# A change to a kernel

A Trainium2 kernel in Tile for eight cores. Each change is traced through the code before it is run; then its result is given, and at the end why.

## The inputs

From the reference program:

~~~python
D_MODEL = 1024
BATCH = 1
SEQ = 512
DEPTH = 2
GRID_W = 64
NA_HEADS = 8
NA_HEAD_DIM = 64
NA_WIN_ROWS = 8
NA_WIN_COLS = 16
NA_W = NA_HEADS * NA_HEAD_DIM
RET_HEADS = 4
RET_QK_DIM = 128
RET_V_DIM = 256
RET_CHUNK = 128
RET_QK_W = RET_HEADS * RET_QK_DIM
RET_V_W = RET_HEADS * RET_V_DIM
ROPE_BASE = 10000.0
IN_SIZES = (NA_W, NA_W, NA_W, RET_QK_W, RET_QK_W, RET_V_W, RET_V_W, D_MODEL, D_MODEL)
IN_SPLITS = tuple(int(s) for s in np.cumsum(IN_SIZES)[:-1])
D_IN = int(sum(IN_SIZES))
D_FF = 2816
CONV_W = 3
PLE_DIM = 256
LN_EPS = 1e-5
GN_EPS = 1e-6
DEEPNORM_ALPHA = (2.0 * DEPTH) ** 0.25
DEEPNORM_BETA = (8.0 * DEPTH) ** -0.25
kernel_name = "hybrid_na2d_retention_deepnorm_encoder"
_drawn_inputs = setup_float32
def setup_float32(seed: int = 0) -> dict:
    key = jax.random.key(0)
    ks = jax.random.split(key, 20)
    f32 = jnp.float32
    nrm = lambda k, shape: jax.random.normal(k, shape, f32)
    beta = DEEPNORM_BETA
    col_scale = np.ones((D_IN,), np.float32)
    col_scale[2 * NA_W:3 * NA_W] = beta
    v0 = 3 * NA_W + 2 * RET_QK_W
    col_scale[v0:v0 + RET_V_W] = beta
    gam = 1.0 - 2.0 ** (-5.0 - np.arange(RET_HEADS))
    base_logit = jnp.asarray(np.log(gam / (1.0 - gam)), f32)
    return {
        "x": nrm(ks[0], (BATCH, SEQ, D_MODEL)),
        "p": nrm(ks[1], (DEPTH, BATCH, SEQ, PLE_DIM)),
        "w_in": nrm(ks[2], (DEPTH, D_MODEL, D_IN)) * (D_MODEL ** -0.5) * jnp.asarray(col_scale),
        "na_rpb": 0.02 * nrm(ks[3], (DEPTH, NA_HEADS, 2 * NA_WIN_ROWS - 1, 2 * NA_WIN_COLS - 1)),
        "ret_decay_f": base_logit + 0.01 * nrm(ks[4], (DEPTH, RET_HEADS)),
        "ret_decay_b": base_logit + 0.01 * nrm(ks[5], (DEPTH, RET_HEADS)),
        "w_branch_a": nrm(ks[6], (DEPTH, NA_W, D_MODEL)) * (NA_W ** -0.5) * beta,
        "w_branch_b": nrm(ks[7], (DEPTH, RET_V_W, D_MODEL)) * (RET_V_W ** -0.5) * beta,
        "w_out": nrm(ks[8], (DEPTH, D_MODEL, D_MODEL)) * (D_MODEL ** -0.5) * beta,
        "ln1_g": 1.0 + 0.02 * nrm(ks[9], (DEPTH, D_MODEL)),
        "ln1_b": 0.02 * nrm(ks[10], (DEPTH, D_MODEL)),
        "w_up": nrm(ks[11], (DEPTH, D_MODEL, 2 * D_FF)) * (D_MODEL ** -0.5) * beta,
        "conv_w": nrm(ks[12], (DEPTH, CONV_W, 2 * D_FF)) * (CONV_W ** -0.5),
        "conv_b": 0.02 * nrm(ks[13], (DEPTH, 2 * D_FF)),
        "w_down": nrm(ks[14], (DEPTH, D_FF, D_MODEL)) * (D_FF ** -0.5) * beta,
        "w_ple_gate": nrm(ks[15], (DEPTH, D_MODEL, D_MODEL)) * (D_MODEL ** -0.5),
        "w_ple_proj": nrm(ks[16], (DEPTH, PLE_DIM, D_MODEL)) * (PLE_DIM ** -0.5) * beta,
        "ln2_g": 1.0 + 0.02 * nrm(ks[17], (DEPTH, D_MODEL)),
        "ln2_b": 0.02 * nrm(ks[18], (DEPTH, D_MODEL)),
    }
def setup_float32(seed=0):
    import zlib
    import numpy as np
    out = dict(_drawn_inputs(seed))
    spreads = {}
    factors = {'na_rpb': 54.139,
     'ret_decay_f': 22.664,
     'ret_decay_b': 22.888,
     'w_branch_a': 5.787,
     'conv_b': 8.0}
    for name, (base, spread) in spreads.items():
        noise = np.random.default_rng([zlib.crc32(name.encode()), seed]).standard_normal(out[name].shape)
        drawn = base * np.exp(spread * noise) if base else spread * noise
        out[name] = __import__('jax').numpy.asarray(drawn.astype(out[name].dtype))
    for name, factor in factors.items():
        out[name] = (out[name] * factor).astype(out[name].dtype)
    return out
def setup_inputs():
    return {k: jnp.asarray(v).astype(jnp.bfloat16) for k, v in setup_float32(0).items()}
~~~

## The kernel

This version passes the check below.

~~~python
import math
import numpy as np
import ml_dtypes
import concourse.bass as bass
import concourse.tile as tile
from concourse import mybir
BF = mybir.dt.bfloat16
F32 = mybir.dt.float32
ACT = mybir.ActivationFunctionType
ALU = mybir.AluOpType
AX = mybir.AxisListType
ET = mybir.EngineType
GROUPS = [list(range(8))]
ALPHA = (2.0 * 2) ** 0.25
FF = 352
FFC = ((0, 128), (128, 128), (256, 96))
LN_EPS, GN_EPS = 1e-5, 1e-6
NEG = -1e30
KEY0 = (0, 8, 24, 32)
LNX = "natural_log_exp_and_others"
def input_shard_spec():
    eight = ("core_a", "core_b", "hbm")
    return {
        "w_down": (None, eight, None),
        "w_ple_gate": (None, None, eight),
        "w_ple_proj": (None, None, eight),
        "na_rpb": (None, eight, None, None),
    }
def _tables():
    bf = ml_dtypes.bfloat16
    p = np.arange(128)
    ident = np.eye(128, dtype=np.float32)
    perm = (p[:, None] == (p[None, :] + 64) % 128).astype(np.float32)
    mean = np.full((128, 128), 1.0 / 256.0, np.float32)
    same = p[:, None] % 64 == p[None, :] % 64
    pair = np.where(same, 0.5, 0.0).astype(np.float32)
    diff = np.where(same, np.where(p[:, None] < 64, 0.5, -0.5), 0.0).astype(np.float32)
    inv = 10000.0 ** (-np.arange(64, dtype=np.float32) / np.float32(64))
    i = np.arange(512)
    pos = ((i // 8 % 8) * 64 + i // 64 * 8 + i % 8).astype(np.float32)
    ang = pos[None, :] * inv[p % 64][:, None]
    trig = np.stack([np.cos(ang), np.sin(ang) * np.where(p < 64, -1.0, 1.0)[:, None]], 1)
    u = np.arange(896)
    delta = (64 * (u // 8 % 8) + 8 * (u // 64) + u % 8 - 48)[None, :] - pos[:128][:, None]
    mask = np.zeros((128, 3, 32), np.float32)
    for v, t in enumerate((0, 1, 3)):
        c = (16 * t + 15 - p // 64 * 8 - p % 8)[:, None]
        kc = KEY0[t] + np.arange(32)[None, :]
        cs = np.clip(c - 8, 0, 48)
        mask[:, v, :] = np.where((kc >= cs) & (kc < cs + 16), 0.0, NEG)
    return (np.concatenate([ident, perm, mean, 8.0 * ident[::-1]], 1).astype(bf), np.concatenate([pair, diff, ident], 1), trig.astype(bf),
            delta.astype(np.float32), mask)
def kernel(tc, ins, outs):
    nc = tc.nc
    V, S, PE = nc.vector, nc.scalar, nc.tensor
    names = ("c_small", "c_pair", "c_trig", "c_delta", "c_mask")
    c_small, c_pair, c_trig, c_delta, c_mask = [
        nc.inline_tensor(a, name=n) for a, n in zip(_tables(), names)]
    dma = nc.sync.dma_start
    with tc.sbuf_pool(name="wt", bufs=1) as wp, tc.sbuf_pool(name="cst", bufs=1) as cp, \
            tc.sbuf_pool(name="act", bufs=1) as ap, tc.sbuf_pool(name="tmp", bufs=2) as tp, \
            tc.psum_pool(name="ps", bufs=8) as pp, \
            tc.manual_schedule(engines={ET.PE, ET.Activation, ET.DVE, ET.SP, ET.Pool}):
        def bank(name, shape=(128, 512), dt=F32):
            return pp.tile(list(shape), dt, name=name, tag="bank")
        S.preload_act_table_set(LNX)
        x = ins["x"]
        small = cp.tile([128, 512], BF, name="small")
        x_in = ap.tile([128, 4, 1024], BF, name="x_in", tag="r2a")
        for t in range(4):
            dma(out=x_in[:, t, :], in_=x[0, t * 128:t * 128 + 128, :])
            if t == 0:
                dma(out=small[:], in_=c_small[:, :])
        ident, perm, mean_m, flip = [small[:, i * 128:i * 128 + 128] for i in range(4)]
        pid = nc.sync.partition_id()
        head = pid // 2
        cb = cp.tile([128, 4], F32, name="cb")
        V.memset(cb[:, 0:1], LN_EPS)
        V.memset(cb[:, 1:2], GN_EPS)
        V.memset(cb[:, 2:3], -0.5 * math.log(128.0))
        W = [dict() for _ in range(2)]
        flight = []
        def hold(i, name):
            tc.add_manual_dep(i.ins, name, mybir.DependencyInfo(
                mybir.DependencyClass.Sync, mybir.DependencyReason.DATA), reason="pace loads")
        gate_on = []
        def paced(out, in_, depth=3):
            i = dma(out=out, in_=in_)
            if len(flight) >= depth:
                hold(i, flight[-depth])
            while gate_on:
                hold(i, gate_on.pop())
            flight.append(i.ins.name)
        def wtile(l, key, shape, tag=None):
            t = wp.tile(shape, BF, name=f"{key}{l}", tag=tag or f"{key}{l}")
            W[l][key] = t
            return t
        def kview(t):
            return t.rearrange("(k p) n -> p k n", p=128)
        def load_qk(l):
            wi = kview(ins["w_in"][l])
            t = wtile(l, "qk", [128, 8, 128])
            paced(t[:, :, 0:64], wi[:, :, bass.ds(pid * 64, 64)])
            paced(t[:, :, 64:128], wi[:, :, bass.ds(pid * 64 + 512, 64)])
        def load_r(l, which):
            wi = kview(ins["w_in"][l])
            if "r" not in W[l]:
                wtile(l, "r", [128, 8, 384])
            off = (head * 128 + 1536, head * 128 + 2048, pid * 128 + 3584)[which]
            paced(W[l]["r"][:, :, which * 128:which * 128 + 128], wi[:, :, bass.ds(off, 128)])
        def load_v(l):
            wi = kview(ins["w_in"][l])
            t = wtile(l, "v", [128, 8, 192])
            paced(t[:, :, 0:64], wi[:, :, bass.ds(pid * 64 + 1024, 64)])
            paced(t[:, :, 64:192], wi[:, :, bass.ds(pid * 128 + 2560, 128)])
        def load_gate(l):
            wi = kview(ins["w_in"][l])
            t = wtile(l, "gate", [128, 8, 256])
            for s in range(2):
                paced(t[:, :, s * 128:s * 128 + 128], wi[:, :, bass.ds(pid * 128 + 4608 + s * 1024, 128)])
        def load_a(l):
            t = wtile(l, "a", [128, 4, 1024], "a")
            for i in range(4):
                paced(t[:, i, :], kview(ins["w_branch_a"][l])[:, i, :])
        def load_sq(l, key, src):
            t = wtile(l, key, [128, 8, 1024], key)
            for k in range(8):
                paced(t[:, k, :], kview(ins[src][l])[:, k, :])
        def load_up(l):
            wu = kview(ins["w_up"][l])
            t = wtile(l, "up", [128, 8, 2 * FF], "up")
            for s in range(2):
                for i in range(2):
                    paced(t[:, 4 * i:4 * i + 4, s * FF:(s + 1) * FF], wu[:, 4 * i:4 * i + 4, bass.ds(pid * FF + s * 2816, FF)])
        def load_pg(l):
            t = wtile(l, "pg", [128, 8, 128])
            paced(t[:], kview(ins["w_ple_gate"][l]))
        def load_dn(l):
            t = wtile(l, "dn", [128, 3, 1024], "dn")
            for i, (o, n) in enumerate(FFC):
                paced(t[0:n, i, :], ins["w_down"][l][o:o + n, :])
        load_qk(0)
        pad = tc.dram_tile([1024], BF, name="pad")
        zero = cp.tile([1, 48], BF, name="zero")
        V.memset(zero[:], 0.0)
        dma(out=pad[16:978].rearrange("(l n) -> l n", l=2)[:, 0:465], in_=ins["na_rpb"].rearrange("l h a b -> l (h a b)"))
        pa = pad[:]
        dma(out=bass.AP(pa.tensor, pa.offset, [[1, 1], [481, 3], [1, 16]]), in_=zero[:].rearrange("p (a b) -> p a b", a=3))
        mask = cp.tile([128, 3, 32], F32, name="mask")
        dec = cp.tile([128, 2, 2], BF, name="dec")
        delta = ap.tile([128, 896], F32, name="delta", tag="r1")
        trig = cp.tile([128, 2, 512], BF, name="trig")
        pair = cp.tile([128, 384], F32, name="pair")
        xr = x[0].rearrange("(r c) f -> r c f", c=64)
        ident_f = pair[:, 256:384]
        x_own = cp.tile([128, 512], BF, name="x_own")
        load_r(0, 0)
        dma(out=mask[:], in_=c_mask[:, :, :])
        window = []
        for l in range(2):
            t = ap.tile([128, 272], BF, name=f"window{l}")
            for i in range(2):
                dma(out=t[64 * i:64 * i + 64, 0:265],
                    in_=bass.AP(pa.tensor, pa.offset + l * 481 + 8 * i, [[31, 8], [1, 8], [1, 265]]))
            window.append(t)
        dma(out=trig[:], in_=c_trig[:, :, :])
        load_r(0, 1)
        for i, nm in enumerate(("ret_decay_f", "ret_decay_b")):
            dma(out=dec[:, i, :], in_=ins[nm][:, bass.ds(head, 1)].rearrange("l o -> o l").partition_broadcast(128))
        dma(out=delta[:], in_=c_delta[:, :])
        load_v(0)
        load_r(0, 2)
        load_gate(0)
        for hf in range(2):
            dma(out=x_own[hf * 64:hf * 64 + 64, :], in_=xr[:, bass.ds(pid * 8, 8), hf * 512:hf * 512 + 512])
        dma(out=pair[:], in_=c_pair[:, :])
        load_a(0)
        grep = cp.tile([128, 4, 2, 512], BF, name="grep")
        def load_grep(i, nm):
            for hf in range(2):
                dma(out=grep[hf * 64:hf * 64 + 64, i, :, :],
                    in_=ins[nm][:, hf * 512:hf * 512 + 512].partition_broadcast(64))
        load_grep(0, "ln1_g")
        load_grep(1, "ln1_b")
        load_sq(0, "b", "w_branch_b")
        cwr = cp.tile([8, 2, FF], BF, name="cwr")
        p_in = ap.tile([128, 2, 4, 256], BF, name="p_in", tag="pin")
        wpp = cp.tile([128, 2, 2, 128], BF, name="wpp")
        def exchange(pairs, **pattern):
            with tc.collective(replica_groups=GROUPS, shared_outs=[o for o, _ in pairs], sems=len(pairs)) as cc:
                incs = [cc.remote_dma_broadcast_einops(o, i, remote_sem=s, **pattern)
                        for (o, i), s in zip(pairs, cc.sems)]
                for (o, _), s, inc in zip(pairs, cc.sems, incs):
                    cc.wait_inc(s, inc, acquire=[o])
        def warm(n):
            wb = bank("warm")
            for i in range(n):
                PE.matmul(wb[:, 0:384], ident, small[:], start=True, stop=True)
        def x_views(xT):
            views = [t[:].rearrange("p r (k t) -> p r k t", k=4) for t in xT]
            rows = [t[:].rearrange("p R (k r c) -> p k r R c", k=4, r=8) for t in xT]
            f = lambda k, a=0, n=8: views[(k % 4) // 2][:, a:a + n, (k // 4) * 2 + k % 2, :]
            f.rows = lambda k: rows[(k % 4) // 2][:, (k // 4) * 2 + k % 2, :, :, :]
            return f
        def gather_x(src):
            xo, xT = [], []
            for h in range(2):
                tr = bank("tr", (128, 2, 2, 64), BF)
                for jj in range(2):
                    j = 2 * h + jj
                    PE.transpose(tr[:, jj, :, :], src[:, j * 128:(j + 1) * 128], ident)
                t = ap.tile([128, 4, 64], BF, name=f"xo{h}", tag=f"xo{h}")
                (V.tensor_copy if h else S.copy)(
                    t[:].rearrange("p (h j) t -> p h j t", h=2), tr[:].rearrange("p j h t -> p h j t"))
                xo.append(t)
                xT.append(ap.tile([128, 8, 256], BF, name=f"xT{h}", tag=f"xT{h}"))
            exchange([(xT[h][:], xo[h][:].rearrange("p k t -> p (k t)")) for h in range(2)],
                     repeat="R p f -> S p R f")
            return x_views(xT)
        KORD = (0, 1, 4, 5, 2, 3, 6, 7)
        xT = [ap.tile([128, 8, 256], BF, name=f"xT{h}", tag=f"xT{h}") for h in range(2)]
        for t in range(4):
            for h in range(2):
                tr = bank("tr", (128, 4, 128), BF)
                for kk in range(4):
                    j = (kk // 2) * 4 + 2 * h + kk % 2
                    PE.transpose(tr[:, kk, :], x_in[:, t, j * 128:j * 128 + 128], ident)
                for i in range(2):
                    (V.tensor_copy if h else S.copy)(
                        xT[h][:].rearrange("p R (k r c) -> p k r R c", k=4, r=8)[:, :, 2 * t + i],
                        tr[:, :, 64 * i:64 * i + 64].rearrange("p k (R c) -> p k R c", R=8))
        xk = x_views(xT)
        bias_t = []
        def bias_table(l):
            be = cp.tile([128, 3, 4, 8, 8], BF, name=f"be{l}")
            wa = window[l][:]
            for v, u0 in enumerate((16, 8, 0)):
                V.tensor_tensor(
                    be[:, v], bass.AP(wa.tensor, wa.offset + u0, [wa.ap[0], [8, 4], [31, 8], [1, 8]]),
                    mask[:, v, :].rearrange("p (R c) -> p R c", R=4).unsqueeze(2).broadcast_to((128, 4, 8, 8)), op=ALU.add)
            bias_t.append(be)
        dec_t = []
        lg = cp.tile([128, 4], F32, name="lg")
        nlg = cp.tile([128, 2], F32, name="nlg")
        def decay_logs():
            sp = cp.tile([128, 4], F32, name="sp")
            decv = dec[:].rearrange("p a l -> p (a l)")
            S.activation(sp[:], decv, ACT.Abs)
            S.activation(sp[:], sp[:], ACT.Exp, scale=-1.0)
            S.activation(sp[:], sp[:], ACT.Ln, bias=1.0)
            V.tensor_scalar(lg[:], decv, 0.0, None, ALU.min)
            V.tensor_tensor(lg[:], lg[:], sp[:], op=ALU.subtract)
            V.tensor_scalar(nlg[:], lg[:, 2:4], -1.0, None, ALU.mult)
        def decay_table(l):
            t1 = ap.tile([128, 896], F32, name="t1", tag="s2a")
            V.tensor_scalar(t1[:], delta[:], 0.0, lg[:, l:l + 1], ALU.max, ALU.mult)
            t2 = ap.tile([128, 896], F32, name="t2", tag="s2b")
            V.tensor_scalar(t2[:], delta[:], 0.0, nlg[:, l:l + 1], ALU.min, ALU.mult)
            V.tensor_tensor(t1[:], t1[:], t2[:], op=ALU.add)
            dt_ = cp.tile([128, 896], BF, name=f"dt{l}")
            S.activation(dt_[:], t1[:], ACT.Exp, bias=cb[:, 2:3])
            dec_t.append(dt_)
        cw = cp.tile([128, 3, 2, 8], F32, name="cw")
        def conv_table():
            cwp = bank("cwp", (128, 3, 2, 8), BF)
            for i, (o, n) in enumerate(FFC):
                for s in range(2):
                    PE.transpose(cwp[0:n, i, s, :], cwr[:, s, o:o + n], ident[0:8, 0:8])
            for i, (o, n) in enumerate(FFC):
                V.tensor_copy(cw[0:n, i, :, :], cwp[0:n, i, :, :])
        ppT = []
        def ple_table(l):
            pt = ap.tile([128, 2, 512], BF, name=f"pt{l}", tag="hg")
            for kk in range(2):
                tb = bank("tb", (128, 4, 128), BF)
                for t in range(4):
                    PE.transpose(tb[:, t, :], p_in[:, l, t, kk * 128:kk * 128 + 128], ident)
                S.copy(pt[:, kk, :], tb[:].rearrange("p t n -> p (t n)"))
            pb = bank("pb")
            for kk in range(2):
                PE.matmul(pb[:], wpp[:, l, kk, :], pt[:, kk, :], start=(kk == 0), stop=(kk == 1))
            pr = cp.tile([128, 512], F32, name=f"pr{l}")
            S.mul(pr[:].rearrange("p (R r c) -> p r R c", R=8, c=8), pb[:].rearrange("p (r R c) -> p r R c", R=8, c=8), 0.5)
            ppT.append(pr)
        def tok(t):
            return t.rearrange("p (s t) -> p s t", s=8)
        def residual(zs):
            lo = 0
            for z in zs:
                n = z.shape[1]
                PE.matmul(z[:], ident_f, xa[:, lo:lo + n], start=True, stop=False, skip_group_check=True)
                lo += n
        def layer_norm(zs, ln, l, last):
            sv = bank("sv", (128, 2))
            PE.matmul(sv[:, 0:1], pair[:, 0:128], cb[:, 0:1], start=True, stop=False, skip_group_check=True)
            st = tp.tile([128, len(zs), 6], F32, name="st")
            cols, lo = [], 0
            for i, z in enumerate(zs):
                V.bn_stats(st[:, i, :], z[:])
                cols.append(slice(lo, lo + z.shape[1]))
                lo += z.shape[1]
            mv = tp.tile([128, 2], F32, name="mv")
            V.bn_aggr(mv[:], st[:].rearrange("p a b -> p (a b)"))
            sm_ = bank("sm_", (128, 1))
            PE.matmul(sv[:, 1:2], pair[:, 128:256], mv[:, 0:1], start=True, stop=True, skip_group_check=True)
            PE.matmul(sv[:, 0:1], pair[:, 0:128], mv[:, 1:2], start=False, stop=True, skip_group_check=True)
            PE.matmul(sm_[:], pair[:, 0:128], mv[:, 0:1], start=True, stop=True)
            rs = tp.tile([128, 2], F32, name="rs")
            S.activation(rs[:, 0:1], sv[:, 1:2], ACT.Square)
            S.activation(rs[:, 1:2], sv[:, 0:1], ACT.Ln, bias=rs[:, 0:1])
            S.activation(rs[:, 0:1], rs[:, 1:2], ACT.Exp, scale=-0.5)
            rs = rs[:, 0:1]
            mm = tp.tile([128, 1], F32, name="mm")
            V.tensor_copy(mm[:], sm_[:])
            g, b = grep[:, ln * 2, l, :], grep[:, ln * 2 + 1, l, :]
            t = tp.tile([128, 512], F32, name="t", bufs=1)
            for z, c in zip(zs, cols):
                V.scalar_tensor_tensor(t[:, c], z[:], mm[:], g[:, c], ALU.subtract, ALU.mult)
            y = tp.tile([128, 512], BF, name="y", bufs=1)
            for c in (slice(0, 256), slice(256, 512)):
                V.scalar_tensor_tensor(y[:, c], t[:, c], rs, b[:, c], ALU.mult, ALU.add)
            if last:
                return y
            xk = gather_x(y)
            nxa = ap.tile([128, 512], F32, name="xa", tag="xa", bufs=2)
            V.scalar_tensor_tensor(t[:], t[:], rs, b, ALU.mult, ALU.add)
            V.tensor_scalar(nxa[:], t[:], ALPHA, None, ALU.mult)
            return xk, nxa
        bias_table(0)
        send1 = ap.tile([128, 8, 192], BF, name="send1")
        V.memset(send1[64:128, :, 128:192], 0.0)
        for l in range(2):
            w = W[l]
            pT = ap.tile([128, 2, 4, 128], BF, name="pT")
            sd = ap.tile([128, 4, 512], BF, name="sd")
            at = ap.tile([128, 4608], BF, name="at", tag="r2a")
            rbs = [at[:, 512 * i:512 * i + 512] for i in range(2)]
            ros = [at[:, 1024 + 512 * i:1536 + 512 * i] for i in range(2)]
            qT, kT = at[0:64, 2048:2560], at[0:64, 2560:3072]
            vs = at[:, 3072:3840].rearrange("p (t n) -> p t n", t=4)
            vs2 = at[:, 3840:4032].rearrange("p (t n) -> p t n", t=3)
            flight_pe = []
            def proj(wt, lo):
                b_ = bank("proj")
                for i, k in enumerate(KORD):
                    mmi = PE.matmul(b_[:], wt[:, k, lo:lo + 128], xk(k), start=(i == 0), stop=(i == 7))
                flight_pe.append(mmi.ins.name)
                return b_
            def scores(g):
                sc = bank("sc", (128, 2, 256))
                for i in range(2):
                    t = 2 * g + i
                    PE.matmul(sc[:, i, :], qT[:, t * 128:t * 128 + 128], kT[:, KEY0[t] * 8:KEY0[t] * 8 + 256],
                              start=True, stop=False)
                    PE.matmul(sc[:, i, :], flip, bias_t[l][:, (0, 1, 1, 2)[t]].rearrange("p a b c -> p (a b c)"), start=False, stop=True)
                return sc
            smx = {}
            def softmax_a(g, sc):
                mx = tp.tile([128, 2], F32, name="mx", bufs=2)
                V.tensor_reduce(mx[:], sc[:], AX.X, ALU.max)
                V.tensor_scalar(mx[:], mx[:], -0.125, None, ALU.mult)
                pe = tp.tile([128, 2, 256], BF, name="pe", bufs=2)
                sm = tp.tile([128, 2], F32, name="sm", bufs=2)
                for i in range(2):
                    S.activation(pe[:, i, :], sc[:, i, :], ACT.Exp, bias=mx[:, i:i + 1], scale=0.125,
                                 accum_out=sm[:, i:i + 1])
                smx[g] = (pe, sm)
            def softmax_b(g):
                pe, sm = smx[g]
                V.reciprocal(sm[:], sm[:])
                for i in range(2):
                    V.tensor_scalar(pe[:, i, :], pe[:, i, :], sm[:, i:i + 1], None, ALU.mult)
            def rotate_b(i):
                rr = bank("rr")
                PE.matmul(rr[:], perm, rbs[i], start=True, stop=True)
                t1 = tp.tile([128, 512], BF, name="rt1", bufs=1)
                V.tensor_tensor(t1[:], rbs[i], trig[:, 0, :], op=ALU.mult)
                t2 = tp.tile([128, 512], BF, name="rt2", bufs=1)
                V.tensor_tensor(t2[:], rr[:], trig[:, 1, :], op=ALU.mult)
                V.tensor_tensor(ros[i], t1[:], t2[:], op=ALU.add)
            qkp = proj(w["qk"], 0)
            if l == 1:
                gate_on.append(flight_pe[-1])
                load_sq(1, "o", "w_out")
                load_up(1)
                load_dn(1)
            S.copy(qT, qkp[0:64, :])
            V.tensor_copy(kT, qkp[64:128, :])
            rq = proj(w["r"], 0)
            S.copy(rbs[0], rq[:])
            softmax_a(0, scores(0))
            if l == 0:
                decay_logs()
            rk = proj(w["r"], 128)
            rotate_b(0)
            S.copy(rbs[1], rk[:])
            softmax_a(1, scores(1))
            softmax_b(0)
            for t in range(4):
                vp = bank("vp", (128, 192))
                for i, k in enumerate(KORD):
                    for e in range(2):
                        PE.matmul(vp[e * 64:e * 64 + 64, :], xk(k, 2 * t + e, 1), w["v"][:, k, :],
                                  start=(i == 0), stop=(i == 7))
                if t == 0:
                    rotate_b(1)
                S.copy(vs[:, t, :], vp[:])
                if l == 0 and t == 0:
                    decay_table(0)
            softmax_b(1)
            for e in range(2):
                V.tensor_copy(vs2[e * 64:e * 64 + 64, :, :], vs[64 - e * 64:128 - e * 64, e:e + 3, 0:64])
            spp = []
            for j in range(4):
                sp_ = bank("sp_")
                PE.matmul(sp_[:], ros[1][:, j * 128:j * 128 + 128], ros[0], start=True, stop=True)
                V.tensor_tensor(sd[:, j, :], sp_[:], dec_t[l][:, 384 - 128 * j:896 - 128 * j], op=ALU.mult)
            for g in range(2):
                tb = bank("ptb", (128, 4, 128), BF)
                for i in range(4):
                    PE.transpose(tb[:, i, :], smx[g][0][:, i // 2, (i % 2) * 128:(i % 2) * 128 + 128], ident)
                (S.copy if g else V.tensor_copy)(pT[:, g, :, :], tb[:])
            gp = proj(w["r"], 256)
            th = tp.tile([128, 512], F32, name="th", tag="ct0")
            S.activation(th[:], gp[:], ACT.Exp, scale=-1.0)
            S.activation(th[:], th[:], ACT.Ln, bias=1.0)
            S.activation(th[:], th[:], ACT.Exp, scale=-1.0)
            V.tensor_tensor(send1[:, :, 64:128], tok(gp[:]), tok(th[:]), op=ALU.mult)
            yap = bank("yap", (64, 512))
            for t in range(4):
                va = (vs[:, 0:2, 0:64], vs2[:, 0:2, :], vs2[:, 1:3, :], vs[:, 2:4, 0:64])[t]
                for kk in range(2):
                    PE.matmul(yap[:, t * 128:t * 128 + 128], va[:, kk, :], pT[:, t // 2, 2 * (t % 2) + kk, :],
                              start=(kk == 0), stop=(kk == 1))
            V.tensor_copy(send1[0:64, :, 128:192], tok(yap[:]))
            op_ = bank("op_")
            for j in range(4):
                PE.matmul(op_[:], vs[:, j, 64:192], sd[:, j, :], start=(j == 0), stop=(j == 3))
            S.copy(send1[:, :, 0:64], tok(op_[:]))
            r1 = ap.tile([128, 8, 192], BF, name="r1", tag="r1")
            exchange([(r1[:], send1[:])], rearrange="R p S f -> S p R f")
            if l == 0:
                xa = ap.tile([128, 512], F32, name="xa", tag="xa", bufs=2)
                V.tensor_scalar(xa[:], x_own[:], ALPHA, None, ALU.mult)
                decay_table(1)
            sendg = ap.tile([128, 8, 128], BF, name="sendg")
            rg = ap.tile([128, 8, 128], BF, name="rg")
            o, sg = r1[:, :, 0:64], r1[:, :, 64:128]
            gs = bank("gs", (128, 4, 64))
            def sigmoid(s, gb):
                e = tp.tile([128, 512], F32, name="ge", tag=f"ct{s}")
                S.activation(e[:], gb[:], ACT.Exp, scale=-1.0)
                S.activation(e[:], e[:], ACT.Ln, bias=1.0)
                S.activation(sendg[:, :, s * 64:s * 64 + 64], tok(e[:]), ACT.Exp, scale=-1.0)
            sigmoid(0, proj(w["gate"], 0))
            ya2 = ap.tile([128, 4, 64], BF, name="ya2")
            S.copy(ya2[0:64, :, :], r1[0:64, 0::2, 128:192])
            S.copy(ya2[64:128, :, :], r1[0:64, 1::2, 128:192])
            g1 = bank("proj")
            for i, k in enumerate(KORD):
                if i == 4:
                    for e in range(2):
                        PE.matmul(gs[:], mean_m, o[:, e::2, :], start=(e == 0), stop=(e == 1))
                mmi = PE.matmul(g1[:], w["gate"][:, k, 128:256], xk(k), start=(i == 0), stop=(i == 7))
                if i == 0 and l == 0:
                    gate_on.append(mmi.ins.name)
                    load_sq(0, "o", "w_out")
                    load_up(0)
                    for s in range(2):
                        for ll in range(2):
                            dma(out=cwr[ll * 3:ll * 3 + 3, s, :], in_=ins["conv_w"][ll][:, bass.ds(pid * FF + s * 2816, FF)])
                        dma(out=cwr[6:8, s, :], in_=ins["conv_b"][:, bass.ds(pid * FF + s * 2816, FF)])
                    for ll in range(2):
                        dma(out=p_in[:, ll, :, :], in_=ins["p"][ll, 0].rearrange("(t p) n -> p t n", p=128))
                        dma(out=wpp[:, ll, :, :], in_=kview(ins["w_ple_proj"][ll]))
                    load_pg(0)
                    load_grep(2, "ln2_g")
                    load_grep(3, "ln2_b")
                    load_dn(0)
            oc = tp.tile([128, 8, 64], BF, name="oc", bufs=1)
            osq = tp.tile([128, 8, 64], BF, name="osq", bufs=1)
            for e in range(2):
                V.tensor_tensor(oc[:, e::2, :], o[:, e::2, :], gs[:], op=ALU.subtract)
                V.tensor_tensor(osq[:, e::2, :], oc[:, e::2, :], oc[:, e::2, :], op=ALU.mult)
            ab = bank("ab", (128, 8, 64))
            for j in range(8):
                for r in range(4):
                    PE.matmul(ab[:, j, :], w["a"][:, r, j * 128:j * 128 + 128], ya2[:, r, :],
                              start=(r == 0), stop=(r == 3))
            gv = bank("gv", (128, 4, 64))
            for e in range(2):
                PE.matmul(gv[:], mean_m, osq[:, e::2, :], start=(e == 0), stop=(e == 1))
            rst = tp.tile([128, 4, 64], F32, name="rst", bufs=1)
            S.activation(rst[:], gv[:], ACT.Ln, bias=cb[:, 1:2])
            S.activation(rst[:], rst[:], ACT.Exp, scale=-0.5)
            sigmoid(1, g1)
            exchange([(rg[:], sendg[:])], rearrange="R p S f -> S p R f")
            yps = [bank("yp", (128, 256)) for _ in range(2)]
            residual(yps)
            yb = tp.tile([128, 8, 64], BF, name="yb", bufs=1)
            V.tensor_tensor(oc[:], oc[:], sg, op=ALU.mult)
            for e in range(2):
                V.tensor_tensor(yb[:, e::2, :], oc[:, e::2, :], rst[:], op=ALU.mult)
            m_a = tp.tile([128, 8, 64], BF, name="m_a", bufs=1)
            V.tensor_tensor(m_a[:], ab[:], rg[:, :, 0:64], op=ALU.mult)
            mg = tp.tile([128, 8, 64], BF, name="mg", bufs=1)
            for q in range(2):
                bb = bank("bb", (128, 4, 64))
                for j in range(4):
                    for r in (0, 2, 4, 6, 1, 3, 5, 7):
                        PE.matmul(bb[:, j, :], w["b"][:, r, (4 * q + j) * 128:(4 * q + j) * 128 + 128], yb[:, r, :],
                                  start=(r == 0), stop=(r == 7))
                qs = slice(4 * q, 4 * q + 4)
                V.tensor_tensor(mg[:, qs, :], bb[:], rg[:, qs, 64:128], op=ALU.mult)
                V.tensor_tensor(mg[:, qs, :], mg[:, qs, :], m_a[:, qs, :], op=ALU.add)
            for pc in range(2):
                for k in range(8):
                    for hf in range(2):
                        c0 = hf * 512 + pc * 256
                        PE.matmul(yps[pc][hf * 64:hf * 64 + 64, :], mg[:, k, :], w["o"][:, k, c0:c0 + 256],
                                  start=False, stop=(k == 7), skip_group_check=True)
            xk, xa = layer_norm(yps, 0, l, False)
            S.preload_act_table(ACT.Gelu_apprx_tanh)
            if l == 0:
                conv_table()
                ple_table(0)
                ple_table(1)
            hg = ap.tile([128, 3, 512], BF, name="hg", tag="hg")
            def conv(up, i, s, n):
                c = cw[0:n, i, s, :]
                t = tp.tile([128, 512], F32, name="ct", tag=f"ct{s}")
                S.activation(t[0:n, :], up[0:n, :], ACT.Identity, bias=c[:, 6 + l:7 + l], scale=c[:, l * 3 + 1:l * 3 + 2])
                V.scalar_tensor_tensor(t[0:n, 1:512], up[0:n, 0:511], c[:, l * 3:l * 3 + 1], t[0:n, 1:512], ALU.mult, ALU.add)
                V.scalar_tensor_tensor(t[0:n, 0:511], up[0:n, 1:512], c[:, l * 3 + 2:l * 3 + 3], t[0:n, 0:511], ALU.mult, ALU.add)
                return t
            for i, (o_, n) in enumerate(FFC):
                ups = [bank("up"), bank("up")]
                order = [(s, k) for s in range(2) for k in KORD]
                if i == 0:
                    order = [(s, k) for g in range(2) for s in range(2) for k in KORD[4 * g:4 * g + 4]]
                for s, k in order:
                    mmi = PE.matmul(ups[s][0:n, :], w["up"][:, k, s * FF + o_:s * FF + o_ + n], xk.rows(k),
                                    start=(k == 0), stop=(k == 7))
                    if l == 0 and i == 0 and not gate_on and len(W[1]) == 0:
                        gate_on.append(mmi.ins.name)
                        load_qk(1)
                        for which in range(2):
                            load_r(1, which)
                        load_v(1)
                        load_r(1, 2)
                        load_gate(1)
                        load_a(1)
                        load_sq(1, "b", "w_branch_b")
                        load_pg(1)
                ta = conv(ups[0], i, 0, n)
                ga = tp.tile([128, 512], BF, name="ga")
                tb_ = conv(ups[1], i, 1, n)
                S.activation(ga[0:n, :], ta[0:n, :], ACT.Gelu_apprx_tanh)
                rc = "p (r R c) -> p r R c"
                V.tensor_tensor(hg[0:n, i, :].rearrange("p (R r c) -> p r R c", R=8, c=8),
                                ga[0:n, :].rearrange(rc, R=8, c=8), tb_[0:n, :].rearrange(rc, R=8, c=8), op=ALU.mult)
            pgp = proj(w["pg"], 0)
            pth = tp.tile([128, 512], F32, name="pth", tag="ct0")
            S.activation(pth[:], pgp[:], ACT.Tanh, scale=0.5)
            sa = ap.tile([128, 8, 320], BF, name="sa", tag="s2a")
            sb_ = ap.tile([128, 8, 256], BF, name="sb_", tag="s2b")
            V.scalar_tensor_tensor(sa[:, :, 256:320], tok(pth[:]), 1.0, tok(ppT[l][:]), ALU.add, ALU.mult)
            r2 = [ap.tile([128, 8, 320], BF, name="r2a", tag="r2a"), ap.tile([128, 8, 256], BF, name="r2b", tag="r2b")]
            for pc, dst in enumerate((sa, sb_)):
                for s in range(8):
                    dp = bank("dp", (128, 256))
                    for i, (o_, n) in enumerate(FFC):
                        for hf in range(2):
                            c0 = hf * 512 + pc * 256
                            PE.matmul(dp[hf * 64:hf * 64 + 64, :], hg[0:n, i, s * 64:s * 64 + 64],
                                      w["dn"][0:n, i, c0:c0 + 256], start=(i == 0), stop=(i == 2))
                    (S.copy if s % 2 else V.tensor_copy)(dst[:, s, 0:256], dp[:])
            zps = [bank("zp", (128, 256)) for _ in range(2)]
            residual(zps)
            S.preload_act_table_set(LNX)
            if l == 0:
                bias_table(1)
            exchange([(r2[0][:], sa[:]), (r2[1][:], sb_[:])], rearrange="R p S f -> S p R f")
            for pc in range(2):
                zp = zps[pc]
                for r in range(8):
                    PE.matmul(zp[:], ident, r2[pc][:, r, 0:256], start=False, stop=False, skip_group_check=True)
                for cc in range(2):
                    for hf in range(2):
                        r = hf * 4 + pc * 2 + cc
                        PE.matmul(zp[hf * 64:hf * 64 + 64, cc * 128:cc * 128 + 128], r2[0][:, r, 256:320], ident,
                                  start=False, stop=True, skip_group_check=True)
            if l == 0:
                xk, xa = layer_norm(zps, 1, l, False)
            else:
                y = layer_norm(zps, 1, l, True)
                got = tc.dram_tile([8, 64, 2, 512], BF, name="got")
                exchange([(got[:, :, :, :], y[:].rearrange_multi_partition("(h t) f -> h t f", h=2))],
                         repeat="R h t f -> S R t h f")
                dst = outs[0][0].rearrange("(r R c) f -> r R (c f)", R=8, c=8)
                src = got.rearrange("R (r c) h f -> r R (c h f)", c=8)
                for i in range(2):
                    dma(out=dst[4 * i:4 * i + 4], in_=src[4 * i:4 * i + 4])
~~~

## The check

Each version is built for the chip and then run in the instruction-level simulator with its race detector on. The run must end, and the outputs must be finite and agree with the reference within bounds. A version can fail by a data race, a semaphore race, a deadlock, NaN or inf, wrong values, a read of memory that it has not written, or a refusal by the build. The simulator fills memory that was never written with NaN and refuses most reads of bytes that still belong to an earlier tile. Tile gives a tile its slot at its first write; tiles of one tag take their slots in the order in which the code first writes them, while other ready work may be reordered; a deadlock over slots is found when the kernel is built.

## Change 1, to the kernel above

~~~diff
--- before.py
+++ after.py
@@ -18,6 +18,7 @@
 NEG = -1e30
 KEY0 = (0, 8, 24, 32)
 LNX = "natural_log_exp_and_others"
+EXT = "exp_and_others"
 def input_shard_spec():
     eight = ("core_a", "core_b", "hbm")
     return {
@@ -48,8 +49,8 @@
         kc = KEY0[t] + np.arange(32)[None, :]
         cs = np.clip(c - 8, 0, 48)
         mask[:, v, :] = np.where((kc >= cs) & (kc < cs + 16), 0.0, NEG)
-    return (np.concatenate([ident, perm, mean, 8.0 * ident[::-1]], 1).astype(bf), np.concatenate([pair, diff, ident], 1), trig.astype(bf),
-            delta.astype(np.float32), mask)
+    return (np.concatenate([ident, perm, mean, 8.0 * ident[::-1]], 1).astype(bf), np.concatenate([pair, diff], 1).astype(bf),
+            trig.astype(bf), delta.astype(np.float16), mask)
 def kernel(tc, ins, outs):
     nc = tc.nc
     V, S, PE = nc.vector, nc.scalar, nc.tensor
@@ -78,6 +79,7 @@
         V.memset(cb[:, 0:1], LN_EPS)
         V.memset(cb[:, 1:2], GN_EPS)
         V.memset(cb[:, 2:3], -0.5 * math.log(128.0))
+        V.memset(cb[:, 3:4], -math.log(2.0))
         W = [dict() for _ in range(2)]
         flight = []
         def hold(i, name):
@@ -116,8 +118,7 @@
         def load_gate(l):
             wi = kview(ins["w_in"][l])
             t = wtile(l, "gate", [128, 8, 256])
-            for s in range(2):
-                paced(t[:, :, s * 128:s * 128 + 128], wi[:, :, bass.ds(pid * 128 + 4608 + s * 1024, 128)])
+            paced(t[:], wi[:, :, bass.ds(pid * 256 + 4608, 256)])
         def load_a(l):
             t = wtile(l, "a", [128, 4, 1024], "a")
             for i in range(4):
@@ -148,50 +149,55 @@
         dma(out=bass.AP(pa.tensor, pa.offset, [[1, 1], [481, 3], [1, 16]]), in_=zero[:].rearrange("p (a b) -> p a b", a=3))
         mask = cp.tile([128, 3, 32], F32, name="mask")
         dec = cp.tile([128, 2, 2], BF, name="dec")
-        delta = ap.tile([128, 896], F32, name="delta", tag="r1")
+        delta = ap.tile([128, 896], mybir.dt.float16, name="delta", tag="r1")
         trig = cp.tile([128, 2, 512], BF, name="trig")
         pair = cp.tile([128, 384], F32, name="pair")
         xr = x[0].rearrange("(r c) f -> r c f", c=64)
         ident_f = pair[:, 256:384]
+        pairb = cp.tile([128, 256], BF, name="pairb")
         x_own = cp.tile([128, 512], BF, name="x_own")
         load_r(0, 0)
         dma(out=mask[:], in_=c_mask[:, :, :])
         window = []
-        for l in range(2):
+        def load_window(l):
             t = ap.tile([128, 272], BF, name=f"window{l}")
             for i in range(2):
                 dma(out=t[64 * i:64 * i + 64, 0:265],
                     in_=bass.AP(pa.tensor, pa.offset + l * 481 + 8 * i, [[31, 8], [1, 8], [1, 265]]))
             window.append(t)
+        load_window(0)
+        load_r(0, 1)
         dma(out=trig[:], in_=c_trig[:, :, :])
-        load_r(0, 1)
         for i, nm in enumerate(("ret_decay_f", "ret_decay_b")):
             dma(out=dec[:, i, :], in_=ins[nm][:, bass.ds(head, 1)].rearrange("l o -> o l").partition_broadcast(128))
+        load_v(0)
         dma(out=delta[:], in_=c_delta[:, :])
-        load_v(0)
         load_r(0, 2)
         load_gate(0)
         for hf in range(2):
             dma(out=x_own[hf * 64:hf * 64 + 64, :], in_=xr[:, bass.ds(pid * 8, 8), hf * 512:hf * 512 + 512])
-        dma(out=pair[:], in_=c_pair[:, :])
+        dma(out=pairb[:], in_=c_pair[:, :])
         load_a(0)
         grep = cp.tile([128, 4, 2, 512], BF, name="grep")
-        def load_grep(i, nm):
-            for hf in range(2):
-                dma(out=grep[hf * 64:hf * 64 + 64, i, :, :],
-                    in_=ins[nm][:, hf * 512:hf * 512 + 512].partition_broadcast(64))
-        load_grep(0, "ln1_g")
-        load_grep(1, "ln1_b")
+        def load_grep(ln, l):
+            for i, nm in enumerate((f"ln{ln}_g", f"ln{ln}_b")):
+                for hf in range(2):
+                    dma(out=grep[hf * 64:hf * 64 + 64, 2 * (ln - 1) + i, l, :],
+                        in_=ins[nm][l:l + 1, hf * 512:hf * 512 + 512].partition_broadcast(64))
         load_sq(0, "b", "w_branch_b")
         cwr = cp.tile([8, 2, FF], BF, name="cwr")
         p_in = ap.tile([128, 2, 4, 256], BF, name="p_in", tag="pin")
         wpp = cp.tile([128, 2, 2, 128], BF, name="wpp")
+        def load_p(l):
+            dma(out=p_in[:, l, :, :], in_=ins["p"][l, 0].rearrange("(t p) n -> p t n", p=128))
+            dma(out=wpp[:, l, :, :], in_=kview(ins["w_ple_proj"][l]))
         def exchange(pairs, **pattern):
-            with tc.collective(replica_groups=GROUPS, shared_outs=[o for o, _ in pairs], sems=len(pairs)) as cc:
-                incs = [cc.remote_dma_broadcast_einops(o, i, remote_sem=s, **pattern)
-                        for (o, i), s in zip(pairs, cc.sems)]
-                for (o, _), s, inc in zip(pairs, cc.sems, incs):
-                    cc.wait_inc(s, inc, acquire=[o])
+            with tc.collective(replica_groups=GROUPS, shared_outs=[p[-1] if len(p) > 2 else p[0] for p in pairs],
+                               sems=len(pairs)) as cc:
+                incs = [cc.remote_dma_broadcast_einops(p[0], p[1], remote_sem=s, **pattern)
+                        for p, s in zip(pairs, cc.sems)]
+                for p, s, inc in zip(pairs, cc.sems, incs):
+                    cc.wait_inc(s, inc, acquire=[p[-1] if len(p) > 2 else p[0]])
         def warm(n):
             wb = bank("warm")
             for i in range(n):
@@ -248,6 +254,7 @@
             S.activation(sp[:], decv, ACT.Abs)
             S.activation(sp[:], sp[:], ACT.Exp, scale=-1.0)
             S.activation(sp[:], sp[:], ACT.Ln, bias=1.0)
+            S.preload_act_table_set(EXT)
             V.tensor_scalar(lg[:], decv, 0.0, None, ALU.min)
             V.tensor_tensor(lg[:], lg[:], sp[:], op=ALU.subtract)
             V.tensor_scalar(nlg[:], lg[:, 2:4], -1.0, None, ALU.mult)
@@ -303,8 +310,8 @@
             V.bn_aggr(mv[:], st[:].rearrange("p a b -> p (a b)"))
             sm_ = bank("sm_", (128, 1))
             PE.matmul(sv[:, 1:2], pair[:, 128:256], mv[:, 0:1], start=True, stop=True, skip_group_check=True)
+            PE.matmul(sm_[:], pair[:, 0:128], mv[:, 0:1], start=True, stop=True)
             PE.matmul(sv[:, 0:1], pair[:, 0:128], mv[:, 1:2], start=False, stop=True, skip_group_check=True)
-            PE.matmul(sm_[:], pair[:, 0:128], mv[:, 0:1], start=True, stop=True)
             rs = tp.tile([128, 2], F32, name="rs")
             S.activation(rs[:, 0:1], sv[:, 1:2], ACT.Square)
             S.activation(rs[:, 1:2], sv[:, 0:1], ACT.Ln, bias=rs[:, 0:1])
@@ -381,9 +388,14 @@
             qkp = proj(w["qk"], 0)
             if l == 1:
                 gate_on.append(flight_pe[-1])
+                load_sq(1, "b", "w_branch_b")
                 load_sq(1, "o", "w_out")
+                load_grep(1, 1)
                 load_up(1)
+                load_pg(1)
+                load_p(1)
                 load_dn(1)
+                load_grep(2, 1)
             S.copy(qT, qkp[0:64, :])
             V.tensor_copy(kT, qkp[64:128, :])
             rq = proj(w["r"], 0)
@@ -422,10 +434,8 @@
                 (S.copy if g else V.tensor_copy)(pT[:, g, :, :], tb[:])
             gp = proj(w["r"], 256)
             th = tp.tile([128, 512], F32, name="th", tag="ct0")
-            S.activation(th[:], gp[:], ACT.Exp, scale=-1.0)
-            S.activation(th[:], th[:], ACT.Ln, bias=1.0)
-            S.activation(th[:], th[:], ACT.Exp, scale=-1.0)
-            V.tensor_tensor(send1[:, :, 64:128], tok(gp[:]), tok(th[:]), op=ALU.mult)
+            S.activation(th[:], gp[:], ACT.Tanh, scale=0.5)
+            V.scalar_tensor_tensor(send1[:, :, 64:128], tok(th[:]), 1.0, tok(gp[:]), ALU.add, ALU.mult)
             yap = bank("yap", (64, 512))
             for t in range(4):
                 va = (vs[:, 0:2, 0:64], vs2[:, 0:2, :], vs2[:, 1:3, :], vs[:, 2:4, 0:64])[t]
@@ -442,6 +452,8 @@
             if l == 0:
                 xa = ap.tile([128, 512], F32, name="xa", tag="xa", bufs=2)
                 V.tensor_scalar(xa[:], x_own[:], ALPHA, None, ALU.mult)
+                V.tensor_copy(pair[:, 0:256], pairb[:])
+                V.tensor_copy(ident_f, ident)
                 decay_table(1)
             sendg = ap.tile([128, 8, 128], BF, name="sendg")
             rg = ap.tile([128, 8, 128], BF, name="rg")
@@ -449,10 +461,11 @@
             gs = bank("gs", (128, 4, 64))
             def sigmoid(s, gb):
                 e = tp.tile([128, 512], F32, name="ge", tag=f"ct{s}")
-                S.activation(e[:], gb[:], ACT.Exp, scale=-1.0)
-                S.activation(e[:], e[:], ACT.Ln, bias=1.0)
-                S.activation(sendg[:, :, s * 64:s * 64 + 64], tok(e[:]), ACT.Exp, scale=-1.0)
-            sigmoid(0, proj(w["gate"], 0))
+                S.activation(e[:], gb[:], ACT.Tanh, scale=0.5)
+                return e
+            def sigmoid_b(s, e):
+                V.tensor_scalar(sendg[:, :, s * 64:s * 64 + 64], tok(e[:]), 0.5, 0.5, ALU.mult, ALU.add)
+            sigmoid_b(0, sigmoid(0, proj(w["gate"], 0)))
             ya2 = ap.tile([128, 4, 64], BF, name="ya2")
             S.copy(ya2[0:64, :, :], r1[0:64, 0::2, 128:192])
             S.copy(ya2[64:128, :, :], r1[0:64, 1::2, 128:192])
@@ -465,23 +478,24 @@
                 if i == 0 and l == 0:
                     gate_on.append(mmi.ins.name)
                     load_sq(0, "o", "w_out")
+                    load_grep(1, 0)
                     load_up(0)
                     for s in range(2):
                         for ll in range(2):
                             dma(out=cwr[ll * 3:ll * 3 + 3, s, :], in_=ins["conv_w"][ll][:, bass.ds(pid * FF + s * 2816, FF)])
                         dma(out=cwr[6:8, s, :], in_=ins["conv_b"][:, bass.ds(pid * FF + s * 2816, FF)])
-                    for ll in range(2):
-                        dma(out=p_in[:, ll, :, :], in_=ins["p"][ll, 0].rearrange("(t p) n -> p t n", p=128))
-                        dma(out=wpp[:, ll, :, :], in_=kview(ins["w_ple_proj"][ll]))
+                    load_p(0)
                     load_pg(0)
-                    load_grep(2, "ln2_g")
-                    load_grep(3, "ln2_b")
-                    load_dn(0)
+            e1 = sigmoid(1, g1)
+            S.preload_act_table_set(LNX)
             oc = tp.tile([128, 8, 64], BF, name="oc", bufs=1)
             osq = tp.tile([128, 8, 64], BF, name="osq", bufs=1)
             for e in range(2):
                 V.tensor_tensor(oc[:, e::2, :], o[:, e::2, :], gs[:], op=ALU.subtract)
                 V.tensor_tensor(osq[:, e::2, :], oc[:, e::2, :], oc[:, e::2, :], op=ALU.mult)
+            sigmoid_b(1, e1)
+            exchange([(rg[:], sendg[:])], rearrange="R p S f -> S p R f")
+            gate_a, gate_b = [rg[:, 4 * i:4 * i + 4, :].rearrange("p R (s t) -> p (R s) t", s=2) for i in range(2)]
             ab = bank("ab", (128, 8, 64))
             for j in range(8):
                 for r in range(4):
@@ -492,9 +506,7 @@
                 PE.matmul(gv[:], mean_m, osq[:, e::2, :], start=(e == 0), stop=(e == 1))
             rst = tp.tile([128, 4, 64], F32, name="rst", bufs=1)
             S.activation(rst[:], gv[:], ACT.Ln, bias=cb[:, 1:2])
-            S.activation(rst[:], rst[:], ACT.Exp, scale=-0.5)
-            sigmoid(1, g1)
-            exchange([(rg[:], sendg[:])], rearrange="R p S f -> S p R f")
+            S.activation(rst[:], rst[:], ACT.Exp, scale=-0.5, bias=cb[:, 3:4])
             yps = [bank("yp", (128, 256)) for _ in range(2)]
             residual(yps)
             yb = tp.tile([128, 8, 64], BF, name="yb", bufs=1)
@@ -502,7 +514,7 @@
             for e in range(2):
                 V.tensor_tensor(yb[:, e::2, :], oc[:, e::2, :], rst[:], op=ALU.mult)
             m_a = tp.tile([128, 8, 64], BF, name="m_a", bufs=1)
-            V.tensor_tensor(m_a[:], ab[:], rg[:, :, 0:64], op=ALU.mult)
+            V.tensor_tensor(m_a[:], ab[:], gate_a, op=ALU.mult)
             mg = tp.tile([128, 8, 64], BF, name="mg", bufs=1)
             for q in range(2):
                 bb = bank("bb", (128, 4, 64))
@@ -511,7 +523,7 @@
                         PE.matmul(bb[:, j, :], w["b"][:, r, (4 * q + j) * 128:(4 * q + j) * 128 + 128], yb[:, r, :],
                                   start=(r == 0), stop=(r == 7))
                 qs = slice(4 * q, 4 * q + 4)
-                V.tensor_tensor(mg[:, qs, :], bb[:], rg[:, qs, 64:128], op=ALU.mult)
+                V.tensor_tensor(mg[:, qs, :], bb[:], gate_b[:, qs, :], op=ALU.mult)
                 V.tensor_tensor(mg[:, qs, :], mg[:, qs, :], m_a[:, qs, :], op=ALU.add)
             for pc in range(2):
                 for k in range(8):
@@ -524,7 +536,6 @@
             if l == 0:
                 conv_table()
                 ple_table(0)
-                ple_table(1)
             hg = ap.tile([128, 3, 512], BF, name="hg", tag="hg")
             def conv(up, i, s, n):
                 c = cw[0:n, i, s, :]
@@ -543,6 +554,9 @@
                                     start=(k == 0), stop=(k == 7))
                     if l == 0 and i == 0 and not gate_on and len(W[1]) == 0:
                         gate_on.append(mmi.ins.name)
+                        load_dn(0)
+                        load_grep(2, 0)
+                        load_window(1)
                         load_qk(1)
                         for which in range(2):
                             load_r(1, which)
@@ -550,8 +564,6 @@
                         load_r(1, 2)
                         load_gate(1)
                         load_a(1)
-                        load_sq(1, "b", "w_branch_b")
-                        load_pg(1)
                 ta = conv(ups[0], i, 0, n)
                 ga = tp.tile([128, 512], BF, name="ga")
                 tb_ = conv(ups[1], i, 1, n)
@@ -592,12 +604,13 @@
                                   start=False, stop=True, skip_group_check=True)
             if l == 0:
                 xk, xa = layer_norm(zps, 1, l, False)
+                S.preload_act_table_set(EXT)
+                ple_table(1)
             else:
                 y = layer_norm(zps, 1, l, True)
-                got = tc.dram_tile([8, 64, 2, 512], BF, name="got")
-                exchange([(got[:, :, :, :], y[:].rearrange_multi_partition("(h t) f -> h t f", h=2))],
-                         repeat="R h t f -> S R t h f")
-                dst = outs[0][0].rearrange("(r R c) f -> r R (c f)", R=8, c=8)
-                src = got.rearrange("R (r c) h f -> r R (c h f)", c=8)
-                for i in range(2):
-                    dma(out=dst[4 * i:4 * i + 4], in_=src[4 * i:4 * i + 4])
+                ro = [wp.tile([64, 8, 512], BF, name=f"ro{hf}", tag="bo"[hf]) for hf in range(2)]
+                exchange([(ro[hf][:], y[hf * 64:hf * 64 + 64, :]) for hf in range(2)],
+                         repeat="R (r c) f -> S (R c) r f", sizes={"c": 8})
+                dst = outs[0][0].rearrange("(r q) f -> q r f", q=64)
+                for hf in range(2):
+                    dma(out=dst[:, :, hf * 512:hf * 512 + 512], in_=ro[hf][:])
~~~

### Trace

**Step 1. The hunks in order.**
- `EXT`, `_tables`: a second activation set name. `c_pair` becomes bf16 with 256 columns, `c_delta` becomes float16.
- `cb[:, 3:4]`: receives -ln 2.
- `load_gate`: one 256-column block at `pid * 256 + 4608`.
- Setup loads: `delta` (tag `r1`) is float16, `pairb` is new, `load_window`, `load_grep(ln, l)` and `load_p(l)` become per-layer functions, some loads change order, `exchange` accepts a third element.
- `decay_logs`: preloads `EXT`. `layer_norm`: two matmuls swap.
- Layer 1 after `qkp`: loads of `b`, `ln1`, `pg`, `p` and `ln2` are added.
- Silu and sigmoid: tanh forms. `pair` is filled by Vector copies. The gate exchange moves earlier and is read through `gate_a`, `gate_b`.
- `ple_table(1)`: moves to the end of layer 0. `load_dn(0)`, `load_grep(2, 0)` and `load_window(1)` move to the first up-projection.
- Output: `ro` tiles in tags `b` and `o` replace the DRAM tile `got`.

**Step 2. Constants.** Does float16 lose `delta`? The column part spans -48 to 448 + 104 + 7 - 48 = 511, and `pos[:128]` spans 0 to 463, so the values are integers between -511 and 511. Float16 holds integers exactly to 2048. The bf16 values 0, 0.5 and -0.5 are exact too. `V.tensor_copy(pair[:, 0:256], pairb[:])` and `V.tensor_copy(ident_f, ident)` fill all 384 columns, and both stand before the first `residual(yps)`.

**Step 3. Slot `r1`.** `delta` takes 1,792 bytes and `r1` takes 8 × 192 × 2 = 3,072. `decay_table(1)` reads `delta` after the traced exchange into `r1`. Do the new Vector copies ahead of it close a wait cycle? They need `pairb`, whose load was issued on SP before `load_a(0)`, and `ident`. Neither needs `r1`, so Vector reaches the last `delta` reads and the slot is freed.

**Step 4. Gates.** Core R loads features R·256 onward, counted from 4608. For R = 0 these are branch A chunks 0 and 1; for R = 3, chunks 6 and 7; for R = 4 the column is 4608 + 1024 = 5632, branch B chunk 0; for R = 7, chunks 6 and 7. `rg[:, 4 * i:4 * i + 4, :].rearrange("p R (s t) -> p (R s) t", s=2)` gives chunk 2R + s, matching `ab[:, j, :]` and `bb`. The strides 128 and 64 merge into one step of 64. `sigmoid_b` computes 0.5·tanh(x/2) + 0.5, the sigmoid. Both halves of `sendg` are written before the exchange.

**Step 5. The factor of two.** `send1` now carries gp·(1 + tanh(gp/2)), which is twice the silu. `rst` is exp(-0.5·ln(v + eps) - ln 2), half its former value. The product through `yb` is unchanged.

**Step 6. Activation tables.** `EXT` is loaded after the last `Ln` of `decay_logs`. Exp and Tanh run until `S.preload_act_table_set(LNX)`, which follows `e1` and precedes the `Ln` of `rst`. The Trainium skill's page "ScalarE: Activation LUTs" lists both exp and tanh in `exp_and_others`. Layer 1 starts after the second `EXT` preload, so its softmax and tanh are covered.

**Step 7. Moved loads of dn, grep, window.** In the first up trip `gate_on` was drained by `load_sq(0, "o", ...)` and `W[1]` is empty, so the block runs once. `load_dn(0)` pops the new gate and precedes the down matmuls. `load_grep(2, 0)` precedes the layer-0 `ln2`. `load_window(1)` precedes `bias_table(1)`, so `window[1]` exists. `load_grep(1, 1)` and `load_grep(2, 1)` precede their layer-1 norms. Its source `[1, 512]` broadcast has the same form as the `dec` load's `[1, 2]`. For `b`, layer 1's load follows layer 0's last reader and precedes layer 1's.

**Step 8. ple_table(1) against its inputs.** Who writes `p_in[:, 1]` and `wpp[:, 1]`? The former loop `for ll in range(2)` filled both layers inside the layer-0 `g1` loop. It is now `load_p(0)`, which writes `p_in[:, 0, :, :]` and `wpp[:, 0, :, :]` only. The other call, `load_p(1)`, sits under `if l == 1:` after `qkp = proj(w["qk"], 0)`.

The reader is in the last `if l == 0:` branch: `xk, xa = layer_norm(zps, 1, l, False)`, `S.preload_act_table_set(EXT)`, `ple_table(1)`. That is the end of trip l = 0, so it is traced before trip l = 1 begins. Inside, with l = 1, the first reads are `PE.transpose(tb[:, t, :], p_in[:, l, t, kk * 128:kk * 128 + 128], ident)` for t = 0 to 3 and kk = 0, 1; then `wpp[:, 1, kk, :]` is a matmul operand.

Could a dependency pull the load ahead? A dependency follows traced order, so the later DMA is a write after those reads and must wait for them. In addition `load_p(1)` follows paced loads gated on layer 1's `qk` matmul, which stands after the transposes on PE. No other line writes those bytes: `p_in` has tag `pin` to itself and `wpp` its own tag. On every schedule the transposes read never-written SBUF.

**Step 9. What it reaches.** The unwritten fill is NaN. If no check refused a read, it would go through `tb`, `pt` and `pb` into `pr1`, which layer 1 multiplies into `sa[:, :, 256:320]`, and so into the output. The cause and first event is the unwritten read.

**Step 10. Output gather.** Source partition r·8 + c from core R lands at partition R·8 + c, free index r. `dst` reads token r·64 + q with q = 8R + c, as the old layout did. Each `ro` takes 8 KiB in a 16 KiB slot whose layer-1 readers come earlier. The builder's handling of the partition split is not shown.

**Step 11. Weighing.** The table, gate, scaling and slot changes close. The one certain fault is the moved `ple_table(1)`, which runs ahead of `load_p(1)`. The forecast is a read of memory that was never written, with NaN as its downstream symptom.

Verdict before the run: it reads memory that it has not written, or goes out of bounds (chance of passing: 3 in 100).

### Result

The version read memory that it had not written, or went out of bounds.

~~~text
concourse.bass_interp.WorkerFailure: Worker process crashed during simulation: 1 (exit code 1), 2 (exit code 1), 3 (exit code 1), 4 (exit code 1), 5 (exit code 1), 6 (exit code 1), 7 (exit code 1), 8 (exit code 1)
Worker 1 raised RuntimeError: Attempt to read data for sbuf tensor wpp_180 (id: 27) accessed memory that's uninitialized
(The other workers' errors are in this exception's `raised`, and on stderr.)
~~~

## Trying a fix

Step 8 found it: `wpp_180` in worker 1's line is `wpp`, whose layer-1 half `ple_table(1)` reads at the end of layer 0, before `load_p(1)`. Exit code 1 came from all eight workers. Moving that load behind `load_a(1)` in the first up trip supplies both halves and keeps the table's new place.

~~~diff
--- before.py
+++ after.py
@@ -394,5 +394,4 @@
                 load_up(1)
                 load_pg(1)
-                load_p(1)
                 load_dn(1)
                 load_grep(2, 1)
@@ -565,4 +564,5 @@
                         load_gate(1)
                         load_a(1)
+                        load_p(1)
                 ta = conv(ups[0], i, 0, n)
                 ga = tp.tile([128, 512], BF, name="ga")
~~~

The block runs once, in layer 0, so both loads are traced before `ple_table(1)` and its reads wait for them. They fill disjoint halves of existing tiles, so space is unchanged and no slot wait is added. `load_a(1)` waits only for earlier `ab` readers. The first fault may have hidden one in the final exchange, whose source splits partitions by `(r c)`; that and numerical bounds are the remaining risks. Chance of passing: 80 in 100.

The patched version passed the check.

The pass confirms the cure: `load_p(1)` is traced before `ple_table(1)`, so its reads wait for the DMAs. It does not single out the final exchange, and the patched version was not run on a chip. The forecast's "waits only for earlier `ab` readers" is false: `paced` also holds those loads. Given up is loading this data in layer 1; right after `load_p(0)` would also do.

## Why change 1 failed

A tile's bytes need a writer traced before their reader, because dependencies follow traced order; this comes from the code and the message. Before change 1 the layer-0 loop `for ll in range(2)` wrote both halves ahead of both table calls. Why `p_in`, transposed earlier in the call, was not the one named is not shown. On a chip (not run) the failing order would compute layer 1's table from stale SBUF.

The trace in hindsight. Step 8 decided it, and it holds. It follows `p_in` to the first read in code order, while the message names `wpp`; the step lists that operand too. Step 9's path to the output was not run, since the simulation stopped at the read. Step 10 left open how the builder treats the partition split of `ro`; the failing version was built and simulated, and the patched version, which leaves those lines alone, completes with them. That pass also covers the tables, gates, factor of two and moved `dn`, `grep` and window loads of steps 2 to 7, as far as the simulator shows. The trace named no second fault, and the run showed none.

To carry over. When a load covering several layers is split into per-layer calls, or a load or its consumer is moved, keep each layer's load call ahead of that layer's first read in traced order, because a load traced later waits for the read instead of feeding it.
